# A change to a kernel

A Trainium2 kernel in raw Bass. Each change is traced through the code before it is run; then its result is given, and at the end why.

## The inputs

From the reference program:

~~~python
D_MODEL = 1024
BATCH = 1
SEQ = 256
DEPTH = 2
N_MIXERS = 2
N_SSM_LAYERS = (DEPTH + 1) // 2
N_ATTN_LAYERS = DEPTH // 2
RMS_EPS = 1e-6
SSM_GROUP = 16
SSM_GROUPS = D_MODEL // SSM_GROUP
SSM_STATE = 64
STEP_MIN = 1e-3
STEP_MAX = 1e-1
ATTN_HEAD_DIM = 64
ATTN_HEADS = D_MODEL // ATTN_HEAD_DIM
DILATED_GROUPS = ((128, 1), (512, 4), (2048, 16))
N_DIL_GROUPS = len(DILATED_GROUPS)
QKV_COLS = N_DIL_GROUPS * 3 * ATTN_HEADS * ATTN_HEAD_DIM
ATTN_BLOCK = 128
ROPE_THETA = 10000.0
PEER_HEADS = 8
PEER_N_KEYS = 128
PEER_N_EXPERTS = PEER_N_KEYS * PEER_N_KEYS
PEER_KEY_DIM = 256
PEER_HALF = PEER_KEY_DIM // 2
PEER_TOPK = 16
PEER_CHUNK = 128
kernel_name = "hybrid_s5_dilated_attn_peer"
_drawn_inputs = setup_inputs
def setup_inputs(seed: int = 0) -> dict:
    key = jax.random.key(seed)
    ks = jax.random.split(key, 20)
    f32 = jnp.float32
    nrm = jax.random.normal
    nA, nB = N_SSM_LAYERS, N_ATTN_LAYERS
    G, P, H = SSM_GROUPS, SSM_STATE, SSM_GROUP
    x = nrm(ks[0], (BATCH, SEQ, D_MODEL), f32)
    norm_mix = 1.0 + 0.02 * nrm(ks[1], (DEPTH, D_MODEL), f32)
    norm_ffn = 1.0 + 0.02 * nrm(ks[2], (DEPTH, D_MODEL), f32)
    norm_final = 1.0 + 0.02 * nrm(ks[3], (D_MODEL,), f32)
    s5_lam_re = -0.5 + 0.01 * nrm(ks[4], (nA, G, P), f32)
    s5_lam_im = jnp.pi * jnp.arange(P, dtype=f32) + 0.01 * nrm(ks[5], (nA, G, P), f32)
    s5_log_step = jax.random.uniform(ks[6], (nA, G), f32,
                                     minval=math.log(STEP_MIN), maxval=math.log(STEP_MAX))
    s5_b_re = nrm(ks[7], (nA, G, P, H), f32) * (2 * H) ** -0.5
    s5_b_im = nrm(ks[8], (nA, G, P, H), f32) * (2 * H) ** -0.5
    s5_c_re = nrm(ks[9], (nA, G, H, P), f32) * (2 * P) ** -0.5
    s5_c_im = nrm(ks[10], (nA, G, H, P), f32) * (2 * P) ** -0.5
    s5_d = nrm(ks[11], (nA, D_MODEL), f32)
    s5_w_glu = nrm(ks[12], (nA, D_MODEL, 2 * D_MODEL), f32) * D_MODEL ** -0.5
    attn_w_qkv = nrm(ks[13], (nB, D_MODEL, QKV_COLS), f32) * D_MODEL ** -0.5
    attn_w_o = nrm(ks[14], (nB, ATTN_HEADS * ATTN_HEAD_DIM, D_MODEL), f32) * (
        ATTN_HEADS * ATTN_HEAD_DIM) ** -0.5
    peer_w_q = nrm(ks[15], (DEPTH, D_MODEL, PEER_HEADS * PEER_KEY_DIM), f32) * D_MODEL ** -0.5
    peer_sub_keys = nrm(ks[16], (DEPTH, PEER_HEADS, 2, PEER_N_KEYS, PEER_HALF), f32) * PEER_HALF ** -0.5
    peer_u = nrm(ks[17], (DEPTH, PEER_N_EXPERTS, D_MODEL), f32) * D_MODEL ** -0.5
    peer_v = nrm(ks[18], (DEPTH, PEER_N_EXPERTS, D_MODEL), f32) * PEER_HEADS ** -0.5
    return {"x": x, "norm_mix": norm_mix, "norm_ffn": norm_ffn, "norm_final": norm_final,
            "s5_lam_re": s5_lam_re, "s5_lam_im": s5_lam_im, "s5_log_step": s5_log_step,
            "s5_b_re": s5_b_re, "s5_b_im": s5_b_im, "s5_c_re": s5_c_re, "s5_c_im": s5_c_im,
            "s5_d": s5_d, "s5_w_glu": s5_w_glu, "attn_w_qkv": attn_w_qkv, "attn_w_o": attn_w_o,
            "peer_w_q": peer_w_q, "peer_sub_keys": peer_sub_keys, "peer_u": peer_u,
            "peer_v": peer_v}
def setup_inputs(seed=0):
    import zlib
    import numpy as np
    out = dict(_drawn_inputs(seed))
    spreads = {}
    factors = {}
    for name, (base, spread) in spreads.items():
        noise = np.random.default_rng([zlib.crc32(name.encode()), seed]).standard_normal(out[name].shape)
        drawn = base * np.exp(spread * noise) if base else spread * noise
        out[name] = __import__('jax').numpy.asarray(drawn.astype(out[name].dtype))
    for name, factor in factors.items():
        out[name] = (out[name] * factor).astype(out[name].dtype)
    return out
~~~

## The kernel

This version passes the check below. Parts that the changes do not touch are left out, as marked.

~~~python
from contextlib import ExitStack
import numpy as np
import concourse.bass as bass
from concourse import mybir
F32 = mybir.dt.float32
U32 = mybir.dt.uint32
ALU = mybir.AluOpType
ACT = mybir.ActivationFunctionType
AX = mybir.AxisListType
P = 128
D = 1024
SEQ = 256
NC = SEQ // P
KT = D // P
EPS = 1e-6
GROUPS, STATE, GH = 64, 64, 16
PAIRS = GROUPS // 2
PPT = PAIRS // KT
HEADS, DH = 16, 64
DILATED = ((128, 1), (512, 4), (2048, 16))
NG = len(DILATED)
PH, NKEYS, TOPK = 8, 128, 16
QUARTERS = 4
QH, QHP = PH // QUARTERS, 2 * PH // QUARTERS
QSTEPS = QH * TOPK
HP = 2 * PH
STEPS = PH * TOPK
RING = 8
PAIRS_G = STEPS // 2
QUAD = 4
TG = P // QUAD
QUADS = STEPS // QUAD
QPQ = QUADS // QUARTERS
BLOCK = 512
NH = HEADS // 2
NEG = -3.0e38
MASKED = -8.0e30
TWO_PI = 6.283185
HALF_PI = 1.5707963
ROUND = 12582912.0
GLU, WQ0, ITEMS0 = 0, 4, 8
QKV, WO, WQ1, ITEMS1 = 0, 18, 20, 24
C_ID, C_RAMP, C_IOTA, C_COS, C_SIN, C_REP, C_ALL = 0, 128, 256, 272, 400, 528, 656
M_AT = (0, NG * P)
M_ALL = NG * P + NG * 2 * P
A_WORDS = 15872
def item(layer, c, i):
    return (ITEMS0 * c if layer == 0 else NC * ITEMS0 + ITEMS1 * c) + i - WQ0
def norm_event(layer, c, ffn):
    return 4 * layer + 2 * c + ffn
def build(nc, x, gains, lam, b_in, c_out, d_skip, w_glu, w_qkv, w_o, w_q, keys, experts, consts,
          masks, out):
    ctx = ExitStack()
    with ctx:
        def sb(name, shape, dt=F32):
            return ctx.enter_context(nc.sbuf_tensor(name, shape, dt))
        def sem(name):
            return ctx.enter_context(nc.semaphore(name))
        X = sb("X", [P, NC, D])
        H = sb("H", [P, D])
# ... lines 61 to 73 left out
        S = sb("S", [P, 2, 2, TG])
# ... lines 75 to 84 left out
        ps = ctx.enter_context(nc.psum_tensor("ps", [P, 8, 512], F32))
        ident = con[:, C_ID:C_ID + P]
# ... lines 87 to 90 left out
        def banks(a, b):
            return ps[:, a:b, :].rearrange("p b n -> p (b n)")
        def view(t, at, *shape):
            n = int(np.prod(shape))
            v = t[:, at:at + n]
            if len(shape) == 2:
                v = v.rearrange("p (a b) -> p a b", a=shape[0])
            if len(shape) == 3:
                v = v.rearrange("p (a b c) -> p a b c", a=shape[0], b=shape[1])
            return v
        def spread(ap, axis, shape):
            return ap.unsqueeze(axis).to_broadcast(shape)
        cosT = view(area, 0, PAIRS, P)
        sinT = view(area, 4096, PAIRS, P)
        WB = view(area, 8192, KT, 2, P)
        CW = view(area, 10240, PAIRS, 2, 32)
        T1, T2, T3, P1, P2, P3, P4 = [view(area, 12288 + 512 * i, PPT, P) for i in range(7)]
        mag, z0re, z0im = [zs[:, i, :] for i in range(3)]
        hflat = Hrep[:, :, :].rearrange("p j d -> p (j d)")
        T4 = P1
        MG = [view(area, 12288 + 512 * i, PPT, P) for i in (4, 5)]
        ZR, ZI = [view(hflat, 512 * i, PPT, P) for i in range(2)]
# ... lines 113 to 123 left out
        EQ = view(gflat, 0, 2 * QSTEPS, TOPK)
# ... lines 125 to 138 left out
        MS = view(qs, 0, PPT, P)
# ... lines 140 to 143 left out
        QT = view(area, 9216, NG, 4, P)
        RA = view(area, 10752, BLOCK)
        RB = view(area, 11264, BLOCK)
        RR = [view(area, 11776 + BLOCK * i, BLOCK) for i in range(2)]
        SS = [view(area, 10752 + 768 * i, 768) for i in range(2)]
        PT = [view(area, 12288 + 768 * i, 768) for i in range(2)]
        mask = view(area, 13824, 2 * NG * P)
        O = view(area, 14592, D)
# ... lines 152 to 182 left out
        tab_pool = sem("tab_pool")
        mg_ready = sem("mg_ready")
        tab_act = sem("tab_act")
        coef_ready = sem("coef_ready")
        c_ready = sem("c_ready")
        pool_step = sem("pool_step")
        zr_ready = sem("zr_ready")
        zi_ready = sem("zi_ready")
        z0_ready = sem("z0_ready")
        pool_prod = sem("pool_prod")
        ms_ready = sem("ms_ready")
        scanned = sem("scanned")
        cw_ready = sem("cw_ready")
        bu_ready = sem("bu_ready")
        bu_used = sem("bu_used")
        prod_ready = sem("prod_ready")
        y_ready = sem("y_ready")
        y_open = sem("y_open")
        y_base = sem("y_base")
        y_gelu = sem("y_gelu")
        sig_ready = sem("sig_ready")
        glu_done = sem("glu_done")
        q_copied = sem("q_copied")
        score_done = sem("score_done")
        score_copied = sem("score_copied")
        best_ready = sem("best_ready")
        gate_exp = sem("gate_exp")
        sel_ready = sem("sel_ready")
        idx_ready = sem("idx_ready")
        first_rows = sem("first_rows")
        h_spread = sem("h_spread")
# ... lines 214 to 241 left out
            def __init__(self, slot):
                self.slot, self.done = slot, 0
            def at(self, phase, n):
                if phase is None:
                    return
                end = STEPS * phase + 2 * min(n, PAIRS_G)
                while self.done < end:
                    self.slot(self.done)
                    self.done += 1
        ON_POOL = {5: 1, 6: 1}
        ACT_TURNS = 3
        TOPK_PARTS = 4
        S5_AT, S5_K = 14, 4
        GLU_AT, NORM1_AT, WQ_AT = 46, 51, 54
        QKV_AT = 6
        PARTS_AT = (1, 2, 3, 4, 5, 6, 8, 9, 11, 12, 15, 16)
        HEADS_AT = 17
        HALF_AT = 21
        WO_AT = 49
        @block.sync
        def _(sp):
# ... lines 263 to 265 left out
            sp.dma_start(gain[:, :], gains[0:1, :].to_broadcast([P, D])).then_inc(gain_in, 16)
            sp.dma_start(WB.rearrange("p a b c -> p (a b c)"), b_in).then_inc(wb_in, 16)
            sp.dma_start(craw[:, :, :, :], c_out).then_inc(craw_in, 16)
            sp.dma_start(con[:, C_IOTA:C_ALL], consts[:, C_IOTA:C_ALL]).then_inc(con_in, 16)
            sp.dma_start(skip[:, :], d_skip).then_inc(skip_in, 16)
            sp.dma_start(X[:, 1, :], x[P:2 * P, :]).then_inc(x_in[1], 16)
            def weights(layer, c, first, last):
                for i in range(first, last):
# ... lines 274 to 284 left out
                    if n >= 2:
                        sp.wait_ge(w_used, n - 1)
                    sp.dma_start(wt[:, n % 2].rearrange("p k n -> p (k n)"), src).then_inc(w_in[n % 2], 16)
            def next_gain(e, n):
                sp.wait_ge(normed, e)
                sp.dma_start(gain[:, :], gains[n:n + 1, :].to_broadcast([P, D])).then_inc(gain_in, 16)
            def load_keys(phase, ready, count):
                sp.wait_ge(ready, count)
                sp.dma_start(keysT, keys[phase // NC]).then_inc(keys_in, 16)
# ... lines 294 to 324 left out
        def _(pe):
# ... lines 326 to 342 left out
            def spread_h(phase, to=(2, 3)):
                pe.wait_ge(normed, norm_event(phase // NC, phase % NC, 1) + 1)
                for u in range(2 * QUAD):
                    j, half = divmod(u, 2)
                    rows_j = slice(TG * j, TG * (j + 1))
                    if u >= len(to):
                        pe.wait_ge(hrep_ready, 2 * QUAD * phase + u - len(to) + 1)
                    pe.matmul(ps[:, to[u % len(to)], :], rep[rows_j, :], H[rows_j, half * 512:(half + 1) * 512],
                              start=True, stop=True, skip_group_check=True).then_inc(h_spread, 1)
            def turn(src, event):
                pe.wait_ge(normed, event + 1)
                for k in range(KT):
                    last = pe.transpose(ps[:, 2 + k // 4, (k % 4) * P:(k % 4 + 1) * P],
                                        src[:, k * P:(k + 1) * P], ident)
                last.then_inc(turned, 1)
            def turn_halves(src, event, use):
                for half in range(2):
                    if half == 0:
                        pe.wait_ge(h_half, use + 1)
                    else:
                        pe.wait_ge(normed, event + 1)
                    for k in range(4 * half, 4 * half + 4):
                        last = pe.transpose(ps[:, 2 + half, (k % 4) * P:(k % 4 + 1) * P],
                                            src[:, k * P:(k + 1) * P], ident)
                    if half == 0:
                        last.then_inc(half_turned, 1)
                last.then_inc(turned, 1)
            def project(n, bank, act):
                pe.wait_ge(w_in[n % 2], 16 * (n // 2 + 1))
                for k in range(KT):
                    last = pe.matmul(ps[:, bank, :], act[:, k, :], wt[:, n % 2, k, :], start=(k == 0),
                                     stop=(k == KT - 1))
                last.then_inc(w_used, 1)
            def project_turned(n, bank, second_half=None):
                pe.wait_ge(w_in[n % 2], 16 * (n // 2 + 1))
                for k in range(KT):
                    if k == KT // 2 and second_half is not None:
                        pe.wait_ge(hT_ready, second_half + 1)
                    for m in range(4):
                        last = pe.matmul(ps[:, bank, m * P:(m + 1) * P], wt[:, n % 2, k, m * P:(m + 1) * P],
                                         hT[:, k, :], start=(k == 0 and m == 0), stop=(k == KT - 1),
                                         skip_group_check=True)
                last.then_inc(w_used, 1)
            def peer_scores(gphase, layer, c, at_norm, at_wq):
# ... lines 387 to 389 left out
                for i in range(QUARTERS + 1):
# ... lines 391 to 393 left out
                    if i < QUARTERS:
                        project_turned(item(layer, c, (WQ0, WQ1)[layer] + i), 4 + i)
                    if i == 1:
                        pe.wait_ge(keys_in, 16 * (ph + 1))
                    if i >= 1:
                        pe.wait_ge(q_copied, QUARTERS * ph + i)
                        for m in range(QHP):
                            hp = QHP * (i - 1) + m
                            last = pe.matmul(ps[:, 3 + i, m * P:(m + 1) * P], qT[:, (i - 1) % 2, m, :],
                                             keysT[:, hp, :], start=True, stop=True,
                                             skip_group_check=True)
                        last.then_inc(score_done, 1)
            def s5_bu(c, k):
                u = KT * c + k
                if k >= 1:
                    pe.wait_ge(bu_used, u)
                if k == KT // 2:
                    pe.wait_ge(hT_ready, norm_event(0, c, 0) + 1)
                for r in range(2):
                    for q in range(PPT):
                        quad = slice(32 * q, 32 * (q + 1))
                        last = pe.matmul(ps[:, 4 + q, r * P:(r + 1) * P], WB[quad, k, r, :],
                                         hT[quad, k, :], start=True, stop=True, skip_group_check=True)
                last.then_inc(bu_ready, 1)
            def open_y():
                pe.transpose(ps[:, 2, 0:P], ident, ident).then_inc(y_open, 1)
            def s5_y(c, k):
                u = KT * c + k
                pe.wait_ge(prod_ready, u + 1)
                if c == 0 and k in ON_POOL:
                    pe.wait_ge(pool_prod, k - min(ON_POOL) + 1)
                if k == 0 and c == 0:
                    pe.wait_ge(cw_ready, 4)
                pe.wait_ge(y_base, u + 1)
                p1, p2, p3, p4 = (Q1, Q2, Q3, Q4) if c == 0 else (P1, P2, P3, P4)
                for i, (w, m) in enumerate(((0, p1), (0, p3), (1, p2), (1, p4))):
                    for q in range(PPT):
                        last = pe.matmul(ps[32 * q:32 * (q + 1), 2, 0:P],
                                         CW[:, PPT * k + q, w, :], m[:, q, :],
                                         start=False, stop=(i == 3),
                                         skip_group_check=True)
                last.then_inc(y_ready, 1)
            def glu_first(k):
                pe.wait_ge(y_gelu, k + 1)
                for i in (2, 0, 3, 1):
                    if k == 0:
                        pe.wait_ge(glu_in[i], 16)
                    if i == 1:
                        if k + 1 < KT:
                            pe.wait_ge(y_base, k + 2)
                        last = pe.matmul(ps[:, 2, P:512], gT[:, k, :], wglu[1][:, k, 0:384], start=False,
                                         stop=(k == KT - 1), skip_group_check=True)
                        if k == KT - 1:
                            last = glu_rest(k)
                    else:
                        bank = (3, None, 0, 1)[i]
                        last = pe.matmul(ps[:, bank, :], gT[:, k, :], wglu[i][:, k, :], start=(k == 0),
                                         stop=(k == KT - 1), skip_group_check=True)
                    if k == KT - 1:
                        last.then_inc(glu_used, 1)
            def glu_rest(k):
                return pe.matmul(ps[:, 4, 0:P], gT[:, k, :], wglu[1][:, k, 384:512], start=(k == 0),
                                 stop=(k == KT - 1), skip_group_check=True)
            def first_scores():
                e = norm_event(0, 0, 1)
                turn_halves(H, e, 1)
                pe.wait_ge(half_copied, 2)
                def score(i):
                    pe.wait_ge(q_copied, i + 1)
                    for m in range(QHP):
                        last = pe.matmul(ps[:, 4 + i, m * P:(m + 1) * P], qT[:, i % 2, m, :],
                                         keysT[:, QHP * i + m, :], start=True, stop=True,
                                         skip_group_check=True)
                    last.then_inc(score_done, 1)
                project_turned(item(0, 0, WQ0), 4, e)
# ... lines 469 to 476 left out
                        score(i - 1)
            def layer0(gphase, c):
                e = norm_event(0, c, 0)
                if c == 0:
                    turn_halves(H, e, 0)
                    pe.wait_ge(half_copied, 1)
                    pe.wait_ge(wb_in, 16)
                else:
                    turn(H, e)
                    g.at(gphase, S5_AT)
                    pe.wait_ge(hT_ready, e + 1)
                    pe.wait_ge(idx_ready, QUARTERS)
                s5_bu(c, 0)
                open_y()
                for k in range(KT):
                    g.at(gphase, S5_AT + S5_K * (k + 1) - 1)
                    if k + 1 < KT:
                        s5_bu(c, k + 1)
                    if c == 0 and k == KT - 1:
                        pe.wait_ge(bu_used, KT)
                        for n in range(k - 1):
                            glu_rest(n)
                    if c == 0 and k:
                        glu_first(k - 1)
                    if c == 0 and k == KT - 1:
                        glu_rest(k - 1)
                    s5_y(c, k)
                if c == 0:
                    glu_first(KT - 1)
                    first_scores()
                    return
                for i in range(4):
                    g.at(gphase, GLU_AT + i)
                    if i == 0:
                        pe.wait_ge(y_gelu, KT * (c + 1))
                    project(item(0, c, GLU + i), 4 + i, gT)
                peer_scores(gphase, 0, c, NORM1_AT, WQ_AT)
            def attn_turn(n):
                m = 2 * (n // 3) + n % 3
                pe.wait_ge(roped, m + 1)
                if m >= 2:
                    pe.wait_ge(qk_copied, m - 1)
                for j in range(4):
                    last = pe.transpose(ps[:, 4 + m % 2, j * P:(j + 1) * P],
                                        RR[m % 2][:, j * P:(j + 1) * P], ident)
                last.then_inc(qk_turned, 1)
            def attn_s(c, half, h):
# ... lines 524 to 535 left out
            def attn_pt(c, half, h):
                u = HEADS * c + NH * half + h
                pe.wait_ge(p_ready, u + 1)
                if u:
                    pe.wait_ge(pT_copied, u)
                for j in range(NG * (c + 1)):
                    last = pe.transpose(ps[:, 5 + j // 4, (j % 4) * P:(j % 4 + 1) * P],
                                        SS[u % 2][:, j * P:(j + 1) * P], ident)
                last.then_inc(p_turned, 1)
# ... lines 545 to 619 left out
        def _(act):
            steps = [0]
            def link(ins):
                steps[0] += 1
                ins.then_inc(act_step, 1)
                act.wait_ge(act_step, steps[0])
# ... lines 626 to 648 left out
            g = Gather(slot)
            def spread_h(phase, src=(2, 3), e=None):
                if phase:
                    act.wait_ge(dots_ready, PAIRS_G * phase)
                for u in range(2 * QUAD):
                    j, half = divmod(u, 2)
                    act.wait_ge(h_spread, 2 * QUAD * phase + u + 1)
                    act.copy(Hrep[:, j, half * 512:(half + 1) * 512],
                             ps[:, src[u % len(src)], :]).then_inc(hrep_ready, 1)
                    if e is not None and u == 3:
                        root(e)
            def root(e):
                act.wait_ge(var_ready, e + 1)
                act.activation(stat[:, 2:3], stat[:, 1:2], ACT.Sqrt).then_inc(root_ready, 1)
            def copy_turn(dst, src_ready, count, done):
                act.wait_ge(src_ready, count)
                act.copy(dst[:, :, :].rearrange("p k t -> p (k t)"), banks(2, 4)).then_inc(done, 1)
            def copy_half(half, event, use):
                if half == 0:
                    act.wait_ge(half_turned, use + 1)
                    act.copy(hT[:, 0:4, :].rearrange("p k t -> p (k t)"), ps[:, 2, :]).then_inc(half_copied, 1)
                else:
                    act.wait_ge(turned, event + 1)
                    act.copy(hT[:, 4:8, :].rearrange("p k t -> p (k t)"), ps[:, 3, :]).then_inc(hT_ready, 1)
# ... lines 673 to 705 left out
            def other_gates(ph, apart):
                for i in range(1, QUARTERS):
                    g.at(ph, apart * (TOPK_PARTS * i - 1) + 1)
                    gate_quarter(ph, i)
# ... lines 710 to 722 left out
            def spread_mag(k):
                if k >= 2:
                    act.wait_ge(zi_ready, k - 1)
                act.copy(MG[k % 2][:, :, 1:P], mag[:, PPT * k:PPT * (k + 1)].unsqueeze(2).to_broadcast(
                    [P, PPT, P - 1])).then_inc(mg_ready, 1)
            def table(k):
                q = slice(PPT * k, PPT * (k + 1))
                if k == 0:
                    act.wait_ge(tab_dve, 1)
                else:
                    act.wait_ge(tab_pool, k)
                link(act.activation(cosT[:, q, :], sinT[:, q, :], ACT.Abs))
                act.activation(cosT[:, q, :], cosT[:, q, :], ACT.Sin, bias=half_pi[:, 0:1], scale=-TWO_PI)
                act.activation(sinT[:, q, :], sinT[:, q, :], ACT.Sin, scale=TWO_PI).then_inc(tab_act, 1)
            def place_c():
                for w, scale in enumerate((1.0, -1.0)):
                    act.wait_ge(c_ready, w + 1)
                    for a in range(2):
                        half = slice(STATE * a, STATE * (a + 1))
                        act.activation(CW[half, :, w, GH * a:GH * (a + 1)], tmpc[half, w], ACT.Copy,
                                       scale=scale).then_inc(cw_ready, 1)
            def base_y(c, k):
                act.activation(ps[:, 2, 0:P], hT[:, k, :], ACT.Copy,
                               scale=skip[:, k:k + 1]).then_inc(y_base, 1)
            def gelu_y(c, k):
                u = KT * c + k
                act.wait_ge(y_ready, u + 1)
                act.activation(gT[:, k, :], ps[:, 2, 0:P], ACT.Gelu_apprx_tanh).then_inc(y_gelu, 1)
                if k + 1 < KT:
                    act.wait_ge(y_gelu, u + 1)
                    base_y(c, k + 1)
            def spread_step(k):
                if k:
                    act.wait_ge(scanned, k)
                act.copy(MS[:, :, 1:P], mag[:, PPT * k:PPT * (k + 1)].unsqueeze(2).to_broadcast(
                    [P, PPT, P - 1])).then_inc(ms_ready, 1)
# ... lines 759 to 792 left out
                def copy_q(i):
                    act.wait_ge(w_used, item(0, 0, WQ0 + i) + 1)
                    if i >= 2:
                        act.wait_ge(score_done, i - 1)
                    act.copy(qT[:, i % 2].rearrange("p k t -> p (k t)"), ps[:, 4 + i, :]).then_inc(q_copied, 1)
# ... lines 798 to 803 left out
            def layer0(gphase, c):
                e = norm_event(0, c, 0)
                copy_turn(hT, turned, e + 1, hT_ready)
                other_gates(0, 1)
                link(act.activation(MS[:, :, 0:1], ramp[:, 0:PPT].unsqueeze(2), ACT.Copy, scale=0.0))
                spread_step(0)
                g.at(gphase, S5_AT)
                act.wait_ge(hT_ready, e + 1)
                act.wait_ge(y_open, c + 1)
                base_y(c, 0)
                for k in range(KT):
                    g.at(gphase, S5_AT + S5_K * (k + 1))
                    if k + 1 < KT:
                        spread_step(k + 1)
                    gelu_y(c, k)
                g.at(gphase, GLU_AT + 4)
                act.wait_ge(w_used, item(0, c, GLU + 4))
                act.activation(sig, banks(6, 8), ACT.Sigmoid).then_inc(sig_ready, 1)
                peer_scores(gphase, 0, c, NORM1_AT, WQ_AT)
            def exp_p(c, half, h):
                u, n = HEADS * c + NH * half + h, NG * P * (c + 1)
                act.wait_ge(nmx_ready, u + 1)
                act.activation(SS[u % 2][:, 0:n], SS[u % 2][:, 0:n], ACT.Exp, bias=nmx[:, u:u + 1],
                               scale=DH ** -0.5, accum_out=den[:, u:u + 1]).then_inc(p_ready, 1)
            def copy_pt(c, half, h):
                u, n = HEADS * c + NH * half + h, NG * P * (c + 1)
                act.wait_ge(p_turned, u + 1)
                if u >= 2:
                    act.wait_ge(pv_done, u - 1)
                act.copy(PT[u % 2][:, 0:n], banks(5, 7)[:, 0:n]).then_inc(pT_copied, 1)
# ... lines 834 to 892 left out
        def _(pool):
# ... lines 894 to 900 left out
            def link(ins):
                steps[0] += 1
                ins.then_inc(pool_step, 1)
                pool.wait_ge(pool_step, steps[0])
            def turns(k):
                q, shape = slice(PPT * k, PPT * (k + 1)), [P, PPT, P]
                pool.tensor_tensor(sinT[:, q, :], spread(ramp, 1, shape), spread(frac[:, q], 2, shape),
                                   ALU.mult).then_inc(x_ready, 1)
            def part_of_turn(k):
                q = slice(PPT * k, PPT * (k + 1))
                if k > ACT_TURNS:
                    pool.wait_ge(x_ready, k - ACT_TURNS)
                pool.wait_ge(whole_ready, k)
                pool.tensor_tensor(sinT[:, q, :], sinT[:, q, :], cosT[:, q, :],
                                   ALU.subtract).then_inc(tab_pool, 1)
            def c_planes_re():
                pool.wait_ge(craw_in, 16)
                pool.wait_ge(coef_ready, 1)
                shape = [P, PAIRS, GH]
                re, im = spread(cre, 2, shape), spread(cim, 2, shape)
                pool.tensor_tensor(tmpc[:, 0], craw[:, 0], re, ALU.mult)
                link(pool.tensor_tensor(tmpc[:, 1], craw[:, 1], im, ALU.mult))
            def c_planes_im():
                shape = [P, PAIRS, GH]
                re, im = spread(cre, 2, shape), spread(cim, 2, shape)
                pool.tensor_tensor(tmpc[:, 0], tmpc[:, 0], tmpc[:, 1], ALU.subtract).then_inc(c_ready, 1)
                pool.wait_ge(c_ready, 1)
                pool.tensor_tensor(tmpc[:, 1], craw[:, 0], im, ALU.mult)
                pool.wait_ge(prod_ready, 1)
                link(pool.tensor_tensor(craw[:, 1], craw[:, 1], re, ALU.mult))
                pool.tensor_tensor(tmpc[:, 1], tmpc[:, 1], craw[:, 1], ALU.add).then_inc(c_ready, 1)
            def products(k):
                co, si = [t[:, PPT * k:PPT * (k + 1), :] for t in (cosT, sinT)]
                if ON_POOL[k] == 2:
                    pool.tensor_tensor(Q2, si, ZR, ALU.mult)
                pool.tensor_tensor(Q4, co, ZI, ALU.mult).then_inc(pool_prod, 1)
                pool.wait_ge(pool_prod, k - min(ON_POOL) + 1)
            def last_state(k):
                q, end = slice(PPT * k, PPT * (k + 1)), slice(P - 1, P)
                pool.tensor_tensor(z0re[:, q].unsqueeze(2), Q1[:, :, end], Q3[:, :, end], ALU.add)
                pool.tensor_tensor(z0im[:, q].unsqueeze(2), Q2[:, :, end], Q4[:, :, end],
                                   ALU.add).then_inc(z0_ready, 1)
            pool.wait_ge(ramp_in, 16)
            pool.wait_ge(lam_dve, 2)
# ... lines 945 to 948 left out
            for k in range(KT):
                pool.wait_ge(prod_ready, k + 1)
                if 1 <= k < KT - 2:
                    part_of_turn(k + 2)
# ... lines 953 to 971 left out
        def _(v):
            steps = [0]
            def link(ins):
                steps[0] += 1
                ins.then_inc(dve, 1)
                v.wait_ge(dve, steps[0])
# ... lines 978 to 996 left out
            def peer_end(phase):
                c = phase % NC
                g.at(phase, PAIRS_G)
                v.wait_ge(v_pe, PAIRS_G * (phase + 1))
                v.tensor_tensor(X[:, c, :], X[:, c, :], banks(0, 2), ALU.add).then_inc(peer_done, 1)
            def norm_sum(c):
                link(v.tensor_tensor_reduce(gflat, X[:, c, :], X[:, c, :], 1.0, 0.0, ALU.mult,
                                            ALU.add, stat[:, 0:1]))
                v.tensor_scalar(stat[:, 1:2], stat[:, 0:1], 1.0 / D, EPS, ALU.mult,
                                ALU.add).then_inc(var_ready, 1)
            def norm_scale(c, e, done, h_free, count):
                v.wait_ge(root_ready, e + 1)
                link(v.reciprocal(stat[:, 3:4], stat[:, 2:3]))
                v.wait_ge(gain_in, 16 * (min(e, 8) + 1))
                if count:
                    v.wait_ge(h_free, count)
                v.scalar_tensor_tensor(out=H[:, :], in0=X[:, c, :], scalar=stat[:, 3:4],
                                       in1=gain[:, :], op0=ALU.mult, op1=ALU.mult).then_inc(done, 1)
            def norm(gphase, start, c, e, done, h_free, count):
                norm_sum(c)
                g.at(gphase, start + 1)
                norm_scale(c, e, done, h_free, count)
            def norm_halves(c, e):
                link(v.tensor_tensor_reduce(gflat, X[:, c, :], X[:, c, :], 1.0, 0.0, ALU.mult,
                                            ALU.add, stat[:, 0:1]))
                v.tensor_scalar(stat[:, 1:2], stat[:, 0:1], 1.0 / D, EPS, ALU.mult,
                                ALU.add).then_inc(var_ready, 1)
                v.wait_ge(root_ready, e + 1)
                link(v.reciprocal(stat[:, 3:4], stat[:, 2:3]))
# ... lines 1026 to 1031 left out
            def s5_lambda():
                v.wait_ge(lam_in, 16)
                v.wait_ge(lam_act, 1)
                v.tensor_tensor(xr, lre, step, ALU.mult).then_inc(lam_dve, 1)
                link(v.tensor_tensor(turn, lim, step, ALU.mult))
                link(v.tensor_scalar(turn, turn, 1.0 / (2.0 * np.pi), None, ALU.mult))
                link(v.tensor_scalar(whole, turn, ROUND, -ROUND, ALU.add, ALU.add))
                v.tensor_tensor(frac, turn, whole, ALU.subtract).then_inc(lam_dve, 1)
                v.wait_ge(lam_dve, 2)
            def s5_tables():
                v.wait_ge(ramp_in, 16)
                for k in range(1):
                    q = slice(PPT * k, PPT * (k + 1))
                    shape = [P, PPT, P]
                    link(v.tensor_tensor(sinT[:, q, :], spread(ramp, 1, shape),
                                         spread(frac[:, q], 2, shape), ALU.mult))
                    link(v.tensor_scalar(cosT[:, q, :], sinT[:, q, :], ROUND, -ROUND, ALU.add, ALU.add))
                    v.tensor_tensor(sinT[:, q, :], sinT[:, q, :], cosT[:, q, :],
                                    ALU.subtract).then_inc(tab_dve, 1)
            def s5_coef():
                v.wait_ge(lam_act, 4)
# ... lines 1053 to 1055 left out
                link(v.tensor_tensor(lbre, mag, cs, ALU.mult))
                v.tensor_tensor(dn, ta, tb, ALU.add)
                link(v.tensor_scalar(lbre, lbre, -1.0, None, ALU.add))
                v.reciprocal(rdn, dn)
                v.tensor_tensor(ta, lbre, lre, ALU.mult)
                link(v.tensor_tensor(tb, lbim, lim, ALU.mult))
                link(v.tensor_tensor(cre, ta, tb, ALU.add))
                v.tensor_tensor(cre, cre, rdn, ALU.mult)
                v.tensor_tensor(ta, lbim, lre, ALU.mult)
                link(v.tensor_tensor(tb, lbre, lim, ALU.mult))
                link(v.tensor_tensor(cim, ta, tb, ALU.subtract))
                v.tensor_tensor(cim, cim, rdn, ALU.mult).then_inc(coef_ready, 1)
            def tile_of(t, k):
                return t[:, PPT * k:PPT * (k + 1), :]
            def s5_rotate(c, k):
                u = KT * c + k
                if u:
                    v.wait_ge(prod_ready, u)
                v.wait_ge(bu_ready, u + 1)
                v.wait_ge(tab_act, k + 1)
                co, si = tile_of(cosT, k), tile_of(sinT, k)
                bre, bim = ps[:, 4:8, 0:P], ps[:, 4:8, P:2 * P]
                v.tensor_tensor(T1, co, bre, ALU.mult)
                v.tensor_tensor(T2, si, bim, ALU.mult)
                link(v.tensor_tensor(T3, si, bre, ALU.mult))
                link(v.tensor_tensor(T1, T1, T2, ALU.add))
                v.tensor_tensor(T2, co, bim, ALU.mult).then_inc(bu_used, 1)
                v.wait_ge(bu_used, u + 1)
                link(v.tensor_tensor(T2, T2, T3, ALU.subtract))
                for src, z0 in ((T1, z0re), (T2, z0im)):
                    last = v.tensor_tensor(src[:, :, 0:1], src[:, :, 0:1],
                                           z0[:, PPT * k:PPT * (k + 1)].unsqueeze(2), ALU.add)
                link(last)
            def s5_scan(c, k):
                u = KT * c + k
                zr, zi = T3, T1
                v.wait_ge(ms_ready, k + 1)
                flat = [t.rearrange("p q t -> p (q t)") for t in (MS, T1, T2, zr, zi)]
                link(v.tensor_tensor_scan(flat[3], flat[0], flat[1], 0.0, ALU.mult, ALU.add))
                v.tensor_tensor_scan(flat[4], flat[0], flat[2], 0.0, ALU.mult, ALU.add).then_inc(scanned, 1)
                v.wait_ge(scanned, k + 1)
                co, si = tile_of(cosT, k), tile_of(sinT, k)
                v.wait_ge(y_ready, u)
                v.tensor_tensor(P1, co, zr, ALU.mult)
                v.tensor_tensor(P2, si, zr, ALU.mult)
                v.scalar_tensor_tensor(out=P3, in0=si, scalar=-1.0, in1=zi, op0=ALU.mult, op1=ALU.mult)
                v.tensor_tensor(P4, co, zi, ALU.mult).then_inc(prod_ready, 1)
            def first_rotate(k):
                v.wait_ge(bu_ready, k + 1)
                v.wait_ge(tab_act, k + 1)
                if k:
                    v.wait_ge(zi_ready, k)
                co, si = tile_of(cosT, k), tile_of(sinT, k)
                bre, bim = ps[:, 4:8, 0:P], ps[:, 4:8, P:2 * P]
                v.tensor_tensor(T1, co, bre, ALU.mult)
                v.tensor_tensor(T2, si, bim, ALU.mult)
                v.tensor_tensor(T3, si, bre, ALU.mult)
                v.tensor_tensor(T4, co, bim, ALU.mult).then_inc(bu_used, 1)
                v.wait_ge(bu_used, k + 1)
                v.tensor_tensor(T1, T1, T2, ALU.add)
                link(v.tensor_tensor(T4, T4, T3, ALU.subtract))
            def first_scan(k):
                v.wait_ge(mg_ready, k + 1)
                if k:
                    v.wait_ge(prod_ready, k)
                if k - 1 in ON_POOL:
                    v.wait_ge(pool_prod, k - min(ON_POOL))
                for src, dst, ready in ((T1, ZR, zr_ready), (T4, ZI, zi_ready)):
                    v.tensor_tensor_scan(dst.rearrange("p q t -> p (q t)"),
                                         MG[k % 2].rearrange("p q t -> p (q t)"),
                                         src.rearrange("p q t -> p (q t)"), 0.0,
                                         ALU.mult, ALU.add).then_inc(ready, 1)
                co, si = tile_of(cosT, k), tile_of(sinT, k)
                if k:
                    v.wait_ge(y_ready, k)
                    v.wait_ge(z0_ready, k)
                v.wait_ge(zr_ready, k + 1)
# ... lines 1133 to 1138 left out
                if k not in ON_POOL:
                    last = v.tensor_tensor(Q4, co, ZI, ALU.mult)
                last.then_inc(prod_ready, 1)
            def first_layer0():
                s5_coef()
# ... lines 1144 to 1148 left out
                for half in range(2):
                    cols = slice(half * BLOCK, (half + 1) * BLOCK)
                    v.wait_ge(sig_ready, half + 1)
                    v.wait_ge(glu_used, 2 + 2 * half)
                    if half == 0:
                        link(v.tensor_tensor(sig[:, cols], sig[:, cols], ps[:, 3, :], ALU.mult))
                    else:
                        v.tensor_tensor(sig[:, BLOCK:896], sig[:, BLOCK:896], ps[:, 2, P:512], ALU.mult)
                        link(v.tensor_tensor(sig[:, 896:D], sig[:, 896:D], ps[:, 4, 0:P], ALU.mult))
                    last = v.tensor_tensor(X[:, 0, cols], X[:, 0, cols], sig[:, cols], ALU.add)
                last.then_inc(glu_done, 1)
                v.wait_ge(glu_done, 1)
                norm_halves(0, norm_event(0, 0, 1))
                v.wait_ge(x_in[1], 16)
                norm_sum(1)
                top_k(None, 0, 0, 0)
            def layer0(gphase, c):
                for k in range(KT):
                    if k == 0:
                        g.at(gphase, S5_AT + 1)
                        v.wait_ge(z0_ready, KT)
                        v.tensor_tensor(z0re, z0re, mag, ALU.mult)
                        link(v.tensor_tensor(z0im, z0im, mag, ALU.mult))
                        s5_rotate(c, 0)
                    g.at(gphase, S5_AT + S5_K * k + 1)
                    s5_scan(c, k)
                    g.at(gphase, S5_AT + S5_K * (k + 1))
                    if k + 1 < KT:
                        s5_rotate(c, k + 1)
                g.at(gphase, GLU_AT + 5)
                v.wait_ge(sig_ready, 3)
                link(v.tensor_tensor(sig, sig, banks(4, 6), ALU.mult))
                v.tensor_tensor(X[:, c, :], X[:, c, :], sig, ALU.add).then_inc(glu_done, 1)
                v.wait_ge(glu_done, c + 1)
                norm(gphase, NORM1_AT, c, norm_event(0, c, 1), normed, None, 0)
                top_k(gphase, WQ_AT + 2, c, 0)
            def top_k(gphase, start, ph, i):
                for part in range(TOPK_PARTS):
                    g.at(gphase, start + part)
                    top_k_part(ph, i, part)
            def top_k_part(ph, i, part):
                c = ph % NC
                (best_of_halves, sum_pairs, best_of_sums, find_experts)[part](ph, c, i)
            def best_of_halves(ph, c, i):
                sc = ps[:, 4 + i, :].rearrange("p (a n) -> p a n", a=QHP)
                if ph == 0 and i == 0:
                    v.wait_ge(con_in, 16)
                v.wait_ge(score_done, QUARTERS * ph + i + 1)
                for m in range(QHP):
                    last = v.max(stop[:, m, 0:8], sc[:, m, :])
                link(last)
                for m in range(QHP):
                    v.match_replace(S2[:, m, :], stop[:, m, 0:8], sc[:, m, :], NEG)
                    last = v.max_index(itop[:, m, 0:8], stop[:, m, 0:8], sc[:, m, :])
                link(last)
# ... lines 1204 to 1216 left out
            def best_of_sums(ph, c, i):
# ... lines 1218 to 1228 left out
                v.tensor_tensor(gex, best, best[:, :, 0:1].to_broadcast([P, QH, TOPK]),
                                ALU.subtract).then_inc(best_ready, 1)
                for h in range(QH):
                    last = v.max_index(pos[:, h, 8:16], best[:, h, 8:16], cand2[:, h, :])
# ... lines 1233 to 1255 left out
            def other_quarters(ph, apart):
                for i in range(1, QUARTERS):
                    for part in range(TOPK_PARTS):
                        g.at(ph, apart * (TOPK_PARTS * (i - 1) + part) + 1)
                        top_k_part(ph, i, part)
            def rope(c, half, j):
# ... lines 1262 to 1277 left out
                v.tensor_tensor(rr[:, :, lo], ra[:, :, lo], rb[:, :, hi], ALU.subtract)
                v.tensor_tensor(rr[:, :, hi], ra[:, :, hi], rb[:, :, lo], ALU.add).then_inc(roped, 1)
            def attn_mask(c, half, h):
                u, n = HEADS * c + NH * half + h, NG * P * (c + 1)
                v.wait_ge(s_done, u + 1)
                if u >= 2:
                    v.wait_ge(p_turned, u - 1)
                at = (1 - c) * 512 * (u % 2)
                v.tensor_tensor_reduce(SS[u % 2][:, 0:n], banks(2, 4)[:, at:at + n], mask[:, 0:n],
                                       1.0, NEG, ALU.add, ALU.max, mx[:, u:u + 1]).then_inc(s_masked, 1)
                v.wait_ge(s_masked, u + 1)
                v.tensor_scalar(nmx[:, u:u + 1], mx[:, u:u + 1], -(DH ** -0.5), None,
                                ALU.mult).then_inc(nmx_ready, 1)
            def attn_scale(c, half):
                u = HEADS * c + NH * half
                v.wait_ge(pv_done, u + NH)
                v.wait_ge(p_ready, u + NH)
                link(v.reciprocal(rden[:, u:u + NH], den[:, u:u + NH]))
                v.tensor_tensor(O[:, half * BLOCK:(half + 1) * BLOCK].rearrange("p (h e) -> p h e", h=NH),
                                ps[:, 7, :].rearrange("p (h e) -> p h e", h=NH),
                                spread(rden[:, u:u + NH], 2, [P, NH, DH]), ALU.mult).then_inc(o_scaled, 1)
            def layer1(gphase, c):
# ... lines 1300 to 1319 left out
                v.wait_ge(w_used, item(1, c, WO + 2))
                v.tensor_tensor(X[:, c, :], X[:, c, :], banks(4, 6), ALU.add).then_inc(wo_done, 1)
                v.wait_ge(wo_done, c + 1)
                norm(gphase, WO_AT + 3, c, norm_event(1, c, 1), normed, None, 0)
# ... lines 1324 to 1345 left out
def _constants():
# ... lines 1347 to 1350 left out
    con[:, C_REP:C_REP + P] = np.tile(np.eye(TG), (QUAD, QUAD))
    inv = np.float32(10000.0) ** (-np.arange(DH // 2, dtype=np.float32) / np.float32(DH // 2))
    ang = np.arange(SEQ, dtype=np.float32)[:, None] * inv.astype(np.float32)[None, :]
    for c in range(NC):
        a = np.tile(ang[c * P:(c + 1) * P], (1, 2))
# ... lines 1356 to 1367 left out
    def by_state(t):
        return t.reshape(PAIRS, 2, STATE).transpose(1, 2, 0).reshape(P, PAIRS)
# ... lines 1370 to 1377 left out
    def by_item(w):
        n = w.shape[1] // BLOCK
        return w.reshape(KT, P, n, BLOCK).transpose(2, 1, 0, 3).reshape(n, P, KT * BLOCK)
# ... lines 1381 to 1397 left out
def kernel(**inputs):
# ... lines 1399 to 1403 left out
    ap = {k: nc.dram_tensor(k, a.shape, mybir.dt.from_np(a.dtype), kind="ExternalInput").ap()
          for k, a in arrays.items()}
    out = nc.dram_tensor("out", (SEQ, D), F32, kind="ExternalOutput").ap()
# ... lines 1407 to 1411 left out
~~~

## The check

Each version is built for the chip and then run in the instruction-level simulator with its race detector on. The run must end, and the outputs must be finite and agree with the reference within bounds. A version can fail by a data race, a semaphore race, a deadlock, NaN or inf, wrong values, a read of memory that it has not written, or a refusal by the build. The simulator fills memory that was never written with NaN and refuses most reads of bytes that still belong to an earlier tile.

## Change 1, to the kernel above

~~~diff
--- before.py
+++ after.py
@@ -195,6 +195,8 @@
         cw_ready = sem("cw_ready")
         bu_ready = sem("bu_ready")
         bu_used = sem("bu_used")
+        rot_ready = sem("rot_ready")
+        sum_ready = sem("sum_ready")
         prod_ready = sem("prod_ready")
         y_ready = sem("y_ready")
         y_open = sem("y_open")
@@ -412,7 +414,8 @@
                 for r in range(2):
                     for q in range(PPT):
                         quad = slice(32 * q, 32 * (q + 1))
-                        last = pe.matmul(ps[:, 4 + q, r * P:(r + 1) * P], WB[quad, k, r, :],
+                        bank, at = (4 + q, r * P) if c == 0 else (4 + q // 2, (q % 2) * 2 * P + r * P)
+                        last = pe.matmul(ps[:, bank, at:at + P], WB[quad, k, r, :],
                                          hT[quad, k, :], start=True, stop=True, skip_group_check=True)
                 last.then_inc(bu_ready, 1)
             def open_y():
@@ -433,6 +436,15 @@
                                          start=False, stop=(i == 3),
                                          skip_group_check=True)
                 last.then_inc(y_ready, 1)
+            def s5_sum(k):
+                pe.wait_ge(rot_ready, k + 1)
+                if k:
+                    pe.wait_ge(scanned, k)
+                for bank, pair in ((6, (T1, T2)), (7, (T3, P1))):
+                    for i, t in enumerate(pair):
+                        last = pe.matmul(ps[:, bank, :], ident, t.rearrange("p q t -> p (q t)"),
+                                         start=(i == 0), stop=(i == 1), skip_group_check=True)
+                last.then_inc(sum_ready, 1)
             def glu_first(k):
                 pe.wait_ge(y_gelu, k + 1)
                 for i in (2, 0, 3, 1):
@@ -489,6 +501,9 @@
                 s5_bu(c, 0)
                 open_y()
                 for k in range(KT):
+                    if c:
+                        g.at(gphase, S5_AT + S5_K * k + 1)
+                        s5_sum(k)
                     g.at(gphase, S5_AT + S5_K * (k + 1) - 1)
                     if k + 1 < KT:
                         s5_bu(c, k + 1)
@@ -1069,35 +1084,36 @@
                 return t[:, PPT * k:PPT * (k + 1), :]
             def s5_rotate(c, k):
                 u = KT * c + k
-                if u:
-                    v.wait_ge(prod_ready, u)
+                v.wait_ge(prod_ready, u)
                 v.wait_ge(bu_ready, u + 1)
                 v.wait_ge(tab_act, k + 1)
                 co, si = tile_of(cosT, k), tile_of(sinT, k)
-                bre, bim = ps[:, 4:8, 0:P], ps[:, 4:8, P:2 * P]
+                b = ps[:, 4:6, :].rearrange("p b (q r n) -> p (b q) r n", q=2, r=2)
+                bre, bim = b[:, :, 0, :], b[:, :, 1, :]
                 v.tensor_tensor(T1, co, bre, ALU.mult)
+                v.tensor_tensor(T3, co, bim, ALU.mult)
                 v.tensor_tensor(T2, si, bim, ALU.mult)
-                link(v.tensor_tensor(T3, si, bre, ALU.mult))
-                link(v.tensor_tensor(T1, T1, T2, ALU.add))
-                v.tensor_tensor(T2, co, bim, ALU.mult).then_inc(bu_used, 1)
+                v.wait_ge(y_ready, u)
+                v.scalar_tensor_tensor(out=P1, in0=si, scalar=-1.0, in1=bre, op0=ALU.mult,
+                                       op1=ALU.mult).then_inc(bu_used, 1)
                 v.wait_ge(bu_used, u + 1)
-                link(v.tensor_tensor(T2, T2, T3, ALU.subtract))
-                for src, z0 in ((T1, z0re), (T2, z0im)):
+                for src, z0 in ((T1, z0re), (T3, z0im)):
                     last = v.tensor_tensor(src[:, :, 0:1], src[:, :, 0:1],
                                            z0[:, PPT * k:PPT * (k + 1)].unsqueeze(2), ALU.add)
-                link(last)
+                last.then_inc(rot_ready, 1)
             def s5_scan(c, k):
                 u = KT * c + k
-                zr, zi = T3, T1
+                zr, zi = T1, T2
                 v.wait_ge(ms_ready, k + 1)
-                flat = [t.rearrange("p q t -> p (q t)") for t in (MS, T1, T2, zr, zi)]
-                link(v.tensor_tensor_scan(flat[3], flat[0], flat[1], 0.0, ALU.mult, ALU.add))
-                v.tensor_tensor_scan(flat[4], flat[0], flat[2], 0.0, ALU.mult, ALU.add).then_inc(scanned, 1)
-                v.wait_ge(scanned, k + 1)
+                v.wait_ge(sum_ready, k + 1)
+                flat = [t.rearrange("p q t -> p (q t)") for t in (MS, zr, zi)]
+                link(v.tensor_tensor_scan(flat[1], flat[0], ps[:, 6, :], 0.0, ALU.mult, ALU.add))
+                v.tensor_tensor_scan(flat[2], flat[0], ps[:, 7, :], 0.0, ALU.mult, ALU.add).then_inc(scanned, 1)
                 co, si = tile_of(cosT, k), tile_of(sinT, k)
                 v.wait_ge(y_ready, u)
                 v.tensor_tensor(P1, co, zr, ALU.mult)
                 v.tensor_tensor(P2, si, zr, ALU.mult)
+                v.wait_ge(scanned, k + 1)
                 v.scalar_tensor_tensor(out=P3, in0=si, scalar=-1.0, in1=zi, op0=ALU.mult, op1=ALU.mult)
                 v.tensor_tensor(P4, co, zi, ALU.mult).then_inc(prod_ready, 1)
             def first_rotate(k):
@@ -1165,12 +1181,12 @@
             def layer0(gphase, c):
                 for k in range(KT):
                     if k == 0:
-                        g.at(gphase, S5_AT + 1)
+                        g.at(gphase, S5_AT)
                         v.wait_ge(z0_ready, KT)
                         v.tensor_tensor(z0re, z0re, mag, ALU.mult)
                         link(v.tensor_tensor(z0im, z0im, mag, ALU.mult))
                         s5_rotate(c, 0)
-                    g.at(gphase, S5_AT + S5_K * k + 1)
+                    g.at(gphase, S5_AT + S5_K * k + 2)
                     s5_scan(c, k)
                     g.at(gphase, S5_AT + S5_K * (k + 1))
                     if k + 1 < KT:
~~~

### Trace

**Step 1. The hunks in order.**
- Two semaphores are added, `rot_ready` and `sum_ready`.
- `s5_bu`: for c = 1 the output moves from bank `4 + q` to bank `4 + q // 2`, at column `(q % 2) * 2 * P + r * P`.
- `s5_sum(k)` is new on PE. It sums T1+T2 into bank 6 and T3+P1 into bank 7 through `ident`.
- PE `layer0`: for c = 1 it calls `s5_sum(k)` after pair 15+4k.
- `s5_rotate`: four products go to T1, T3, T2 and P1, and the add and the subtract that combined the products are removed. z0 is added to T1 and T3, then `rot_ready` is incremented.
- `s5_scan`: it reads PSUM banks 6 and 7 and writes T1 and T2. The wait on `scanned` moves later.
- DVE `layer0`: rotate 0 now comes after pair 14, and scan k after pair 16+4k.

**Step 2. Is the bank view consistent with the writer?** For q = 0..3 and r = 0, PE writes (4,0), (4,256), (5,0), (5,256). For r = 1 it writes 128 columns further on. The reader is `"p b (q r n) -> p (b q) r n"` with q=2, r=2, n=128. The strides are b 512 and q 256, so (b q) merges at 256. `bre` and `bim` are [128,4,128], and index 2b+q matches the writer. The layout agrees.

**Step 3. Is the arithmetic the same?** Before, T1 = co·bre + si·bim and T2 = co·bim − si·bre. Now bank 6 holds co·bre + si·bim. Bank 7 holds co·bim plus P1 = −si·bre. z0 is added once to each sum, through T1 and T3. Each bank gets start on its first matmul and an add on its second. Each operand is 4·128 = 512 columns, which is one full bank. The values match.

**Step 4. Are the operands written and legal?** T1, T2, T3 and P1 are written in full by rotate before `rot_ready`, so the identity matmul meets no unwritten word. DVE products take one PSUM and one SBUF input, and each scan takes MS from SBUF and one PSUM bank. No instruction has two PSUM inputs. This closes.

**Step 5. Can PE read T1 too early, or DVE overwrite it too early?** `s5_sum(k)` waits `rot_ready >= k+1`, which is incremented by the last z0 add on the in-order DVE queue. Before the z0 adds, `bu_used >= u+1` covers the products. The scan writes T1 and T2 after `sum_ready >= k+1`, carried by the last of the four matmuls, and matmuls complete in order. P1 is overwritten by the scan after that same wait. T3 is next written by rotate k+1, which is later on DVE. No race is found here.

**Step 6. Can rotate's P1 overwrite P1 while `s5_y` reads it?** Rotate k waits `y_ready >= 8+k` first. At k=0 that is 8, meaning all of c=0. At k=3 it is 11, so `s5_y(1,2)` is complete. At k=7 it is 15. This closes.

**Step 7. Banks 6 and 7 against other users.** The quarter scores were in banks 4 to 7; PE waits `idx_ready >= QUARTERS` before `s5_bu(1,0)`, hence before any sum. `s5_sum(k)` also waits `scanned >= k`, and the first scan is linked before the second. GLU writes bank 4 onwards after `y_gelu >= 16`, which follows the last `y_ready`, so it follows the last scan. Parts of the peer code are left out, but the printed order closes this.

**Step 8. Does the delayed `scanned` wait lose an order?** P1 and P2 read zr = T1, which `link` has finished. P3 and P4 read zi = T2 after `scanned >= k+1`. The P1 and P2 products need nothing from the second scan. Closed.

**Step 9. Is there a cycle of waits?** Trip 0: PE does pair 14, `s5_bu(0)` and `open_y`, then pair 15 and sum 0. DVE does pair 14, rotate 0, pairs 15 and 16, then scan 0. PE then reaches pair 17, `s5_bu(1)` (`bu_used >= 9`, given) and `s5_y(0)` (`prod_ready >= 9`, given by scan 0). DVE goes to 18 and rotate 1, which needs `y_ready >= 9`; PE supplies it from position 17. A middle trip k=3 puts sum at 27, scan at 28, y at 29 and rotate 4 at 30. The last, k=7, puts sum at 43, scan at 44 and y at 45, below `GLU_AT` 46. `slot` is left out, but no printed wait closes a cycle.

**Step 10. Are PE's own writes into banks 4 and 5 safe?** The matmul takes `WB[quad, k, r, :]` and `hT[quad, k, :]` with `quad = slice(32 * q, 32 * (q + 1))`. So K = 32, and q selects row tile 0, 32, 64 or 96. The output is all 128 partitions.
- Before, each row tile had its own bank `4 + q`.
- Now r=0 issues q=0 into bank 4 columns 0–127, then q=1 into bank 4 columns 256–383. q=2 and q=3 do the same in bank 5. At r=1 the pattern repeats.

The only waits precede the loops, so nothing separates q=0 from q=1. The Trainium skill on TensorE says matmuls of different row groups run concurrently, starting about 4 ns apart. Its PSUM page says different row tiles must not access one bank at the same time, that software has to keep them apart, and that disjoint columns do not help. Four or more fp32 columns per matmul raise the collision error, and here there are 128.

Does in-order completion close this? It does not: the ban is on simultaneous access, while completion order only fixes which matmul ends first. The flags do no harm, since every matmul starts its own columns and nothing accumulates.

**Step 11. Do other printed matmuls share a bank over row tiles?** `spread_h` also uses 32-row slices, but its return to a bank waits `hrep_ready`. `s5_y` shares bank 2 over column tiles with K = 128, which is allowed. `s5_sum` uses all rows. Only the changed `s5_bu` breaks the rule.

**Step 12. Weighing.** Semaphores, values, views and the order between engines all hold. The one fault is two row tiles writing one bank with no wait, in every trip of c = 1. It is met at `s5_bu(1,0)`, before the sum. The doubt is whether the simulator models concurrency inside PE or treats its queue as serial; in the latter case the version would pass. The forecast is a PSUM bank conflict between q=0 and q=1 in bank 4.

Verdict before the run: it fails with a data race (chance of passing: 42 in 100).

### Result

The version failed with a data race.

~~~text
PsumBankConflict: PSUM bank conflict (core 0): PE WRITE(ps) and the earlier PE WRITE(ps) both use PSUM bank 4, partitions 0-31, and nothing orders them: the earlier instruction is PE instruction #466 and engine PE is only synchronized with PE instructions through #457. PSUM collision: two Tensor Engine matmuls from different row tiles (stationary operands at SBUF partitions 0 and 32, tiling mode 32x128) write the same PSUM bank quadrant (partitions 0-127 and 0-127) without ordering. The PE array runs different row tiles of one tiling mode concurrently; on trn2 this is NRT error 1004 (PSUM_COLLISION) at 4 or more fp32 columns per matmul and silently wrong sums at 1-2 columns.
Prior Instruction I-773 :  PE Matmult wait:S[idx_ready]>=4 out=[dt.float32@ps_set+2048:[[4096, 128], [1, 128]]] in=[dt.float32@hT_set:[[1024, 32], [1, 128]], dt.float32@area_set+8192:[[15872, 32], [1, 128]]] start_tensor_calc=True stop_tensor_calc=True tile_size=(32, 128) tile_position=(0, 0) 
Current Instruction I-774 :  PE Matmult out=[dt.float32@ps_set+2304:[[4096, 128], [1, 128]]] in=[dt.float32@hT_set+32768:[[1024, 32], [1, 128]], dt.float32@area_set+516096:[[15872, 32], [1, 128]]] start_tensor_calc=True stop_tensor_calc=True tile_size=(32, 128) tile_position=(32, 0) 
~~~

## Trying a fix

Step 10 found this fault. I-773 is `s5_bu(1, 0)` with q=0 (row tile 0, offset 2048, bank 4) and I-774 is q=1 (row tile 32, offset 2304, the same bank). A repair can order the row tiles that share a bank.

~~~diff
--- before.py
+++ after.py
@@ -198,4 +198,5 @@
         rot_ready = sem("rot_ready")
         sum_ready = sem("sum_ready")
+        bu_half = sem("bu_half")
         prod_ready = sem("prod_ready")
         y_ready = sem("y_ready")
@@ -412,10 +413,14 @@
                 if k == KT // 2:
                     pe.wait_ge(hT_ready, norm_event(0, c, 0) + 1)
-                for r in range(2):
-                    for q in range(PPT):
-                        quad = slice(32 * q, 32 * (q + 1))
+                for q in (0, 2, 1, 3):
+                    if c and q == 1:
+                        pe.wait_ge(bu_half, k + 1)
+                    quad = slice(32 * q, 32 * (q + 1))
+                    for r in range(2):
                         bank, at = (4 + q, r * P) if c == 0 else (4 + q // 2, (q % 2) * 2 * P + r * P)
                         last = pe.matmul(ps[:, bank, at:at + P], WB[quad, k, r, :],
                                          hT[quad, k, :], start=True, stop=True, skip_group_check=True)
+                    if c and q == 2:
+                        last.then_inc(bu_half, 1)
                 last.then_inc(bu_ready, 1)
             def open_y():
~~~

For c = 1, q=0 and q=2 use banks 4 and 5. Only after the last of those matmuls completes do q=1 and q=3 enter these banks. One increment and one wait occur per k, so `bu_half` reaches `k + 1` and adds no cycle. The next call is already held by `bu_used`. Addresses and values stay. The remaining risks are one more semaphore and a later fault in the new sums that the first stop hid. Chance of passing: 85 in 100.

The patched version passed the check.

The run confirms that ordering the row tiles of each shared bank is enough for the check; the patched version was not run on a chip. The patch cures the fault. It gives up the overlap of q=0 and q=2 with q=1 and q=3 for c = 1, and q=1 also waits for q=2, which it need not. The reordered loops for c = 0 were not tested alone.

## Why change 1 failed

The deciding rule is in the message and in the PSUM page of the Trainium skill: different row tiles must not access one bank at the same time, and software must keep them apart. Before the change, `ps[:, 4 + q, r * P:(r + 1) * P]` gave each row tile its own bank. A chip would be harmed too: the page gives error 1004 at 4 or more fp32 columns, and each matmul here has 128 (not run).

The trace in hindsight. The forecast was right, and step 10 decided it. Step 11 correctly clears `spread_h`, whose reuse of a bank waits on `hrep_ready`.

Step 12's doubt, whether the simulator "treats its queue as serial", is settled: it does not for row tiles, so 42 was too cautious. Steps 7 and 9 lean partly on left-out code, namely what `idx_ready` covers and what `slot` waits for. The failing run stopped too early to test them; the patched version ran to the end with the same sums and waits in place, and showed no second fault.

To carry over. When a change packs matmuls from different row tiles of one tiling mode (here K = 32, at operand start partitions 0, 32, 64 and 96) into fewer PSUM banks, with outputs in the same bank quadrants, check that each row tile keeps its own bank, or that a completion wait or an explicit drain separates the tiles sharing one; disjoint columns and PE queue order do not suffice.
